# A change to a kernel

A Trainium2 kernel in raw Bass. Each change is traced through the code before it is run; then its result is given, and at the end why.

## The inputs

From the reference program:

~~~python
D_MODEL = 1024
BATCH = 1
SEQ = 1024
DEPTH = 2
DEC_BATCH = 8
DEC_SEQ = 16
PAST_LEN = 2048
CHUNK = 64
N_MIXERS = 2
N_CONV_LAYERS = (DEPTH + 1) // 2
N_HGRN_LAYERS = DEPTH // 2
CONV_K = 31
HG_HEADS = 8
HG_DK = D_MODEL // HG_HEADS
HG_DV = D_MODEL // HG_HEADS
HG_BLOCK = 16
D_FF = 2816
FFN_K = 3
EPS = 1e-6
kernel_name = 'hybrid_conformer_hgrn2_stream_step'
_drawn_inputs = setup_inputs
def setup_inputs(seed: int = 0) -> dict:
    key = jax.random.key(seed)
    ks = iter(jax.random.split(key, 32))
    def nrm(shape, scale):
        return jax.random.normal(next(ks), shape, jnp.float32) * scale
    D, F = D_MODEL, D_FF
    NC, NH = N_CONV_LAYERS, N_HGRN_LAYERS
    return {
        'x_prompt': nrm((BATCH, SEQ, D), 1.0),
        'x_sample': nrm((DEC_BATCH, DEC_SEQ, D), 1.0),
        'cache_conv': nrm((NC, DEC_BATCH, CONV_K - 1, D), 0.5),
        'state_hgrn': nrm((NH, DEC_BATCH, HG_HEADS, HG_DK, HG_DV), 0.5),
        'cache_ffn': nrm((DEPTH, DEC_BATCH, FFN_K - 1, 2 * F), 1.0),
        'norm_mix_w': 1.0 + nrm((DEPTH, D), 0.02),
        'norm_ffn_w': 1.0 + nrm((DEPTH, D), 0.02),
        'norm_final_w': 1.0 + nrm((D,), 0.02),
        'cv_w_pw1': nrm((NC, D, 2 * D), D ** -0.5),
        'cv_b_pw1': nrm((NC, 2 * D), 0.02),
        'cv_w_dw': nrm((NC, CONV_K, D), CONV_K ** -0.5),
        'cv_b_dw': nrm((NC, D), 0.02),
        'cv_ln_g': 1.0 + nrm((NC, D), 0.02),
        'cv_ln_b': nrm((NC, D), 0.02),
        'cv_w_pw2': nrm((NC, D, D), D ** -0.5),
        'cv_b_pw2': nrm((NC, D), 0.02),
        'hg_w_in': nrm((NH, D, 4 * D), D ** -0.5),
        'hg_lb_logits': nrm((NH, D), 0.5),
        'hg_norm_w': 1.0 + nrm((NH, D), 0.02),
        'hg_w_o': nrm((NH, D, D), D ** -0.5),
        'ff_w_up': nrm((DEPTH, D, 2 * F), D ** -0.5),
        'ff_b_up': nrm((DEPTH, 2 * F), 0.02),
        'ff_w_dw': nrm((DEPTH, FFN_K, 2 * F), FFN_K ** -0.5),
        'ff_b_dw': nrm((DEPTH, 2 * F), 0.02),
        'ff_w_down': nrm((DEPTH, F, D), F ** -0.5),
        'ff_b_down': nrm((DEPTH, D), 0.02),
    }
def setup_inputs(seed=0):
    import zlib
    import numpy as np
    out = dict(_drawn_inputs(seed))
    spreads = {}
    factors = {'norm_final_w': 8.2,
     'cv_ln_g': 2.974,
     'cv_ln_b': 3.327,
     'hg_norm_w': 22.359,
     'cv_b_pw2': 2.715,
     'ff_b_dw': 3.55,
     'ff_b_down': 2.781}
    for name, (base, spread) in spreads.items():
        noise = np.random.default_rng([zlib.crc32(name.encode()), seed]).standard_normal(out[name].shape)
        drawn = base * np.exp(spread * noise) if base else spread * noise
        out[name] = __import__('jax').numpy.asarray(drawn.astype(out[name].dtype))
    for name, factor in factors.items():
        out[name] = (out[name] * factor).astype(out[name].dtype)
    return out
~~~

## The kernel

This version passes the check below. Parts that the changes do not touch are left out, as marked.

~~~python
from contextlib import ExitStack
import concourse.bass as bass
from concourse import mybir
ALU = mybir.AluOpType
ACT = mybir.ActivationFunctionType
F32 = mybir.dt.float32
F32R = mybir.dt.float32r
U8 = mybir.dt.uint8
P = 128
D = 1024
SEQ = 1024
NB, NS = 8, 16
# ... lines 13 to 20 left out
FT = FF // P
# ... lines 22 to 93 left out
    at = 0 if i == 0 and half == 0 else 6 * (i // 2) + (2 * (i % 2) + 1 if half else 2 if i % 2 else -2)
    return (D_F1 if layer else D_F0) + at
def down_stored(layer, x):
    j, half = divmod(x, 2)
# ... lines 98 to 110 left out
class Count:
    def __init__(self, sem):
        self.sem, self.n, self.i, self.per = sem, 0, 0, 0
    def inc(self, ins):
        self.n += 1
        return ins.then_inc(self.sem, 1)
# ... lines 117 to 124 left out
def build(nc, d_w, d_x, d_par, d_taps, d_ffp, d_fhist, d_chist, d_state, d_const, d_mask,
          o_y, o_convp, o_convs, o_hgp, o_hgs, o_ffn):
    with ExitStack() as ctx:
        def sb(name, shape, dt=F32):
            return ctx.enter_context(nc.sbuf_tensor(name, shape, dt))
        def sem(name):
            return ctx.enter_context(nc.semaphore(name))
# ... lines 132 to 147 left out
        def over(name, at, shape, dt=F32):
# ... lines 149 to 152 left out
        X_AT, XH_AT, W_AT = 0, KD * T, 3 * KD * T
# ... lines 154 to 165 left out
        U = over("U", XH_AT + U_AT, [P, 2, 2 + SEQ + NB * (2 + NS)])
# ... lines 167 to 176 left out
        HGA = sb("HGA", [P, ARENA_F])
        at = [0]
# ... lines 179 to 197 left out
        at[0] = squares_at
        CSQ = cut(3, T, of=HGA)
        CACC = WT_FLAT[:, 2 * BLK * SW:2 * BLK * SW + T]
        at[0] = 4 * T
# ... lines 202 to 208 left out
        at[0] = 3 * T
        DIAG = cut(T)
        at[0] = XB_LOW
        FFP = cut(2 * FT, 5)
        NEGB = cut(2 * FT)
        CB = cut(2 * FT)
        at[0] = 2 * (ARENA_F // 2) - 2 * T
        assert XB_LOW + 7 * 2 * FT <= at[0]
        FHIST = HGA[:, at[0]:at[0] + 4 * FT * NB].rearrange("p (a b) -> p a b", a=2 * FT)
        UOUT = HGA[:, at[0] + T:at[0] + T + 2 * FT * (2 + 2 * NB)].rearrange("p (a b) -> p a b", a=2 * FT)
        SQ_IN, ACC_IN = cut(1, T), cut(T)
        at[0] = 10 * T
        SQ = cut(2, T)
        ACC = cut(T)
        at[0] = 0
# ... lines 224 to 292 left out
        PS, MB = BANKS[:, 0:2 * NCH, :], BANKS[:, 2 * NCH:8, :]
        SMALL_AT = (NCH * 512, 2 * NCH * 512)
        FLAT = BANKS.rearrange("p b w -> p (b w)")
        def ps(n):
            return PS[:, (n % 2) * NCH:(n % 2 + 1) * NCH, 0:CW]
        def ps_bank(n, c):
            return PS[:, (n % 2) * NCH + c, 0:CW]
        def pieces(v):
            return v.rearrange("p (c w) -> p c w", c=NCH)
        def big_place(what, h):
            p = 1 if (what, h) == ("Q", 0) else 0
            return PS[:, p * NCH:(p + 1) * NCH, 0:CW]
        def small(what):
            p = small_place(what)
            return FLAT[:, SMALL_AT[p]:SMALL_AT[p] + (SEQ if p else T)]
        SUM_ORDER = (2, 0, 1)
        def sums_of(c):
            return BANKS[:, 2, 0:CW] if c == 2 else MB[:, c, 0:CW]
        STREAM_SUMS = FLAT[:, SMALL_AT[0] + T:SMALL_AT[0] + T + P]
        def chunk(what, c):
            return small(what)[:, c * P:(c + 1) * P]
        def ps_prompt(n):
            return (PS[:, (n % 2) * NCH:(n % 2) * NCH + 2, 0:CW], ps_bank(n, 2)[:, 0:LAST_PROMPT])
        def ps_streams(n):
            return ps_bank(n, 2)[:, LAST_PROMPT:CW].rearrange("p (b s) -> p b s", b=NB)
        raw_ld = [sem("raw_ld0"), sem("raw_ld1")]
        w_hi = sem("w_hi")
        w_split = sem("w_split")
        ps_full = sem("ps_full")
        ps_free = [sem("ps_free0"), sem("ps_free1")]
        mb_full = sem("mb_full")
        mb_free = sem("mb_free")
        x_in = [sem(f"x_in{m}") for m in range(KD)]
        const_in = sem("const_in")
        hist_in = [sem(f"hist_in{b}") for b in range(3)]
        cache_out = [sem(f"cache_out{b}") for b in range(3)]
        glu_free = [sem(f"glu_free{b}") for b in range(3)]
        taps_in, wp_zero, wp_rdy, wp_out = sem("taps_in"), sem("wp_zero"), sem("wp_rdy"), sem("wp_out")
        wt_zero, wt_in = sem("wt_zero"), sem("wt_in")
        xt_rdy, bt_rdy, bt_free, str_rdy = sem("xt_rdy"), sem("bt_rdy"), sem("bt_free"), sem("str_rdy")
        last_conv, taps_done = sem("last_conv"), sem("taps_done")
        mg_rdy = sem("mg_rdy")
        fpar_in = sem("fpar_in")
        ffn_out = sem("ffn_out")
        state_in, state_out = sem("state_in"), sem("state_out")
        mask_in = sem("mask_in")
        outs = sem("outs")
        eps_rdy = sem("eps_rdy")
        lb_in, lb_exp = sem("lb_in"), sem("lb_exp")
        dv = sem("dv")
        av = sem("av")
        x_hi = sem("x_hi")
        x_lo = sem("x_lo")
        x_used = sem("x_used")
        sq_rdy = sem("sq_rdy")
        sq_add = sem("sq_add")
        glu_sig = sem("glu_sig")
        glu_done = sem("glu_done")
        yc_rdy = sem("yc_rdy")
        ysq_rdy = sem("ysq_rdy")
        pair_rdy = sem("pair_rdy")
        msum = sem("msum")
        mean_full, stmp_rdy, ln_out, ln_hi_pool = sem("mean_full"), sem("stmp_rdy"), sem("ln_out"), sem("ln_hi_pool")
        yn_rdy = sem("yn_rdy")
        var_full, root_rdy, spread_full = sem("var_full"), sem("root_rdy"), sem("spread_full")
        ln_hi, ln_lo = sem("ln_hi"), sem("ln_lo")
        gate_read = sem("gate_read")
        yd_rdy = sem("yd_rdy")
        tab_rdy = sem("tab_rdy")
        tap_done = sem("tap_done")
        ca_done = sem("ca_done")
        silu_done = sem("silu_done")
        g_rdy = sem("g_rdy")
        g_hi = sem("g_hi")
        g_lo = sem("g_lo")
        a_full, a_free = sem("a_full"), sem("a_free")
        bank_read = sem("bank_read")
        up_raw = [sem("up_raw0"), sem("up_raw1")]
        op_sum, op_hi, op_lo = sem("op_sum"), sem("op_hi"), sem("op_lo")
        xb_y, xb_sum, xb_hi, xb_lo = sem("xb_y"), sem("xb_sum"), sem("xb_hi"), sem("xb_lo")
# ... lines 373 to 378 stand in the diff
        kept, o_rdy = sem("kept"), sem("o_rdy")
        f_sig = sem("f_sig")
        gate_silu = sem("gate_silu")
        vm_rdy = sem("vm_rdy")
        kq = sem("kq")
        osq_rdy = sem("osq_rdy")
        norm_rdy = sem("norm_rdy")
        y_rdy = sem("y_rdy")
        last_bank, last_add, sq_near, acc_rdy, last_sq = [sem(n) for n in (
            "last_bank", "last_add", "sq_near", "acc_rdy", "last_sq")]
        fin_sums, fin_root, fin_diag, fin_spread, fin_twice, fin_copy = [sem(n) for n in (
            "fin_sums", "fin_root", "fin_diag", "fin_spread", "fin_twice", "fin_copy")]
        x_scaled, y_pool = sem("x_scaled"), sem("y_pool")
        def third(k):
            return slice(k * CW, (k + 1) * CW)
        def lin(i, per, c):
            return i * per + c if per else c
        def full(eng, n, i=0, per=0):
            eng.wait_ge(ps_full, lin(i, per, n + 1))
        def emptied(eng, n, i=0, per=0):
            eng.wait_ge(ps_free[n % 2], lin(i, per // 2, n // 2 + 1))
        def full_small(eng, what, h):
            eng.wait_ge(s_full, small_no(what, h) + 1)
        def emptied_small(eng, what, h):
            eng.wait_ge(s_free[small_place(what)], small_rank(what, h) + 1)
        def full_big(eng, what, h):
            eng.wait_ge(a_full, big_no(what, h) + 1)
        def emptied_big(eng, what, h):
            eng.wait_ge(a_free, big_no(what, h) + 1)
        def unit_tile(u):
            def ffn(x, t0):
                return t0 + 4 * x + 3
            if u < U_PW2:
                return pw1_tile("GV"[u % 2], u // 2)
            if u < U_F0:
                return T_PW2 + u - U_PW2
            if u < U_HG:
                return ffn(u - U_F0, T_F0)
            if u < U_F1:
                assert u >= U_WO, u
                return T_HG + u - U_WO
            return ffn(u - U_F1, T_F1)
        def blocks(eng, c):
            for q in range(4):
                own = slice(q * BLK, (q + 1) * BLK)
                for t in range(2):
                    taps = bass.AP(WPD.tensor, (c * P + q * BLK) * WPAD + (1 - t) * BLK,
                                   [[1, BLK], [WPAD, BLK], [1, BLK]])
                    eng.dma_start(WT[own, :, t, own], taps).then_inc(wt_in, 16)
        block = ctx.enter_context(nc.Block())
        @block.sync
        def _(sp):
            def load(u, s):
                sp.dma_start(WRAW[:, s, :], d_w[u]).then_inc(raw_ld[s], 16)
            sp.dma_start(X[:, 0, :], d_x[0]).then_inc(x_in[0], 16)
            load(0, 0)
            for m in range(1, KD):
                sp.dma_start(X[:, m, :], d_x[m]).then_inc(x_in[m], 16)
                if m == 3:
                    load(1, 1)
            def ffn(layer, u0):
                def up_load(i):
                    if i == 0:
                        sp.wait_ge(x_used, layer * (KD - 1) + 2)
                    elif i == 1:
                        sp.wait_ge(xb_lo, low_no(layer, *LAST_LOW))
                        sp.wait_ge(res_kept[2], 32 * (layer + 1))
                    else:
                        sp.wait_ge(op_lo, PRODUCTS * (layer * FT + i - 1))
                    for a in range(2):
                        sp.dma_start(RAW[i % 2][:, a, :], d_w[up_stored(layer, i, a)]).then_inc(up_raw[i % 2], 16)
                def down_load(x):
                    u = u0 + x
                    sp.dma_start(WRAW[:, u % 2, :], d_w[down_stored(layer, x)]).then_inc(raw_ld[u % 2], 16)
                def x_again(m):
                    sp.wait_ge(res_kept[m // 2], 32 * (layer + 1))
                    sp.dma_start(regained(m), XKEPT[m]).then_inc(x_back[m], 16)
                def done(s):
                    sp.wait_ge(up_done, PRODUCTS * (layer * FT + FT - 1) + s + 1)
                for i in range(FT):
# ... lines 459 to 642 left out
        def _(pe):
# ... lines 644 to 752 left out
            def convolved(c, g0=0, g1=BLK):
# ... lines 754 to 758 left out
                for g in range(g0, g1):
# ... lines 760 to 763 left out
                    for t in range(2):
                        blocks_of = XT[t][:, g, :].rearrange("p (r b) -> p r b", r=1).broadcast_to([P, times, COLS])
# ... lines 766 to 824 left out
                big(pw1_tile("V", c), U_PW1 + 2 * c + 1, between=with_conv(c - 1) if c - 1 in TOEPLITZ else None)
# ... lines 826 to 925 left out
                            ins = nc.tensor.matmul(big_place("V", 0)[:, c, :], w, x[:, k, third(c)],
                                                   start=(k == 0 and q == 0), stop=(k == KD - 1 and q == 2))
# ... lines 928 to 1171 left out
        def _(act):
# ... lines 1173 to 1198 left out
            def streams(c):
                return GLUS[c % 3][:, PW:].rearrange("p (b s) -> p b s", b=NB)
            def history_in(c):
# ... lines 1202 to 1204 left out
                act.dma_start(streams(c)[:, :, 0:HIST], d_chist[c]).then_inc(hist_in[c % 3], 16)
# ... lines 1206 to 1211 left out
            def history_out(c):
                act.wait_ge(glu_done, c + 1)
                act.dma_start(o_convs[c], streams(c)[:, :, NS:NS + HIST]).then_inc(cache_out[c % 3], 16)
# ... lines 1215 to 1221 left out
            def by_blocks(c):
# ... lines 1223 to 1227 left out
                for t in range(NCH):
# ... lines 1229 to 1231 left out
                    ins = A(by_group[:, g0:g1, :], PS[:, n % 2 * NCH + t, 0:(g1 - g0) * COLS]
                            .rearrange("p (g b) -> p g b", b=COLS), ACT.Copy)
# ... lines 1234 to 1238 left out
            def new_streams(c):
                act.wait_ge(stmp_rdy, TOEPLITZ.index(c) + 1)
                A(X[:, c, SEQ:T].rearrange("p (b s) -> p b s", b=NB), STMP[:, :, 0:NS], ACT.Copy).then_inc(str_rdy, 1)
# ... lines 1242 to 1293 left out
            for c in range(NCH):
                for k in range(KD):
# ... lines 1296 to 1298 left out
                    if k % 2 == 0:
                        act.wait_ge(ln_out, KD * c + k + 1)
                        A(XH[:, k, third(c)], x, ACT.Copy).then_inc(ln_hi, 1)
# ... lines 1302 to 1306 left out
            def ffn(layer, t0, m0, q0, gain, late):
# ... lines 1308 to 1329 left out
                    elif s == B21:
                        ins = A(out, half(2 * p + 1, 0), ACT.Identity, scale=PAR[:, gain, 2 * p + 1:2 * p + 2])
                    elif s == B22:
                        act.wait_ge(xb_y, layer * PAIRS + p + 1)
                        ins = A(out, whole(s, p), ACT.Identity)
                    else:
                        act.wait_ge(xb_sum, sum_no(layer, s, p))
                        ins = A(out, whole(s, p), ACT.Identity, scale=g) if s == T1 else A(out, whole(s, p), ACT.Identity)
                    ins.then_inc(xb_hi, 1)
                def cast(i, s):
                    gi = layer * FT + i
                    r = PRODUCTS * gi + s
                    if i == 0 and s < RING:
                        act.wait_ge(w_split, U_F1 if layer else U_F0)
                        if s in (0, 5):
                            full(act, t0 - 2)
                        elif s in (2, 3):
                            full(act, t0 - 1)
                    else:
                        act.wait_ge(up_done, r - RING + 1)
                    if s in (B11, B21, T4):
                        act.wait_ge(up_raw[i % 2], 32 * (gi // 2 + 1))
                        source = raw(i, 1, 1) if s == T4 else raw(i, 0, s)
                    else:
                        n, t = {NT2: (2, 1), T1: (1, 0), NT3: (4, 1), B22: (3, 0)}[s]
                        act.wait_ge(op_sum, 4 * gi + n)
                        source = tmp(t)
                    A(op(r)[:, 0], source, ACT.Copy).then_inc(op_hi, 1)
                xf = x_final(t0)
                xf(0)
                act.dma_start(FFP, d_ffp[layer]).then_inc(fpar_in, 16)
                for p in range(2):
                    if p:
                        xf(2)
                    keep(2 * p)
                    square(2 * p)
                    high(B11, p)
                    xf(2 * p + 1)
                    keep(2 * p + 1)
                    square(2 * p + 1)
                    high(B21, p)
                    scaled(p)
                    for s in (NT2, T1, NT3, B22, T4):
                        high(s, p)
                for m in (4, 5):
                    xf(m)
                    keep(m)
                    square(m)
                scaled(2)
                for s in (T1, NT2, B22):
                    high(s, 2)
                xf(6)
                keep(6)
                square(6)
                for s in (NT3, B11, T4, B21):
                    high(s, 2)
                high(B11, 3)
                cast(0, 0)
                cast(0, 1)
                xf(7)
                scaled(3)
                high(B21, 3)
                square(7)
                cast(0, 2)
                cast(0, 3)
                for s in (T1, NT2, NT3, T4, B22):
                    high(s, 3)
                keep(7)
                A(RSTD[:, 0:1], EPSC, ACT.Sqrt)
                act.wait_ge(sq_add, q0 + KD)
                act.dma_start(FHIST, d_fhist[layer]).then_inc(hist_ld, 16)
                def roots():
                    for n, c in enumerate(SUM_ORDER):
                        act.wait_ge(mb_full, m0 + n + 1)
                        A(RSTD[:, third(c)], sums_of(c), ACT.Sqrt, bias=EPSC, scale=1.0 / D).then_inc(mb_free, 1)
                def streams(half):
                    return U[:, half, 2 + SEQ:].rearrange("p (b s) -> p b s", b=NB)[:, :, 2:]
                def first_half(i, s, half):
                    A(U[:, half, 2:2 + HALF], region(i, s), ACT.Copy).then_inc(read_a, 1)
                def second_half(i, s, half):
# ... lines 1410 to 1416 stand in the diff
                    else:
                        act.wait_ge(a_rdy, gi + 1)
                    if gi:
                        act.wait_ge(g_rdy, gi)
                        if half == 0:
                            act.wait_ge(g_kept, 32 * gi)
                    A(C[:, half, :], U[:, half, 2:EXT], ACT.Identity, bias=CB[:, at:at + 1],
                      scale=FFP[:, at, FW2:FW2 + 1]).then_inc(tap_done, 1)
                    bias = FFP[:, at, FBU:FBU + 1]
                    A(UOUT[:, at, 0:2], U[:, half, SEQ:SEQ + 2], ACT.Identity, bias=bias)
                    ac.inc(A(UOUT[:, at, 2:].rearrange("p (b s) -> p b s", b=NB),
                             U[:, half, 2 + SEQ:].rearrange("p (b s) -> p b s", b=NB)[:, :, NS:NS + 2],
                             ACT.Identity, bias=bias))
                def silu(i):
                    act.wait_ge(ca_done, layer * FT + i + 1)
                    A(C[:, 0, :], C[:, 0, :], ACT.Silu).then_inc(silu_done, 1)
                def spill(i):
                    act.wait_ge(g_rdy, layer * FT + i + 1)
                    act.dma_start(GKEPT[layer, i, :, 0:SEQ], C[:, 0, 0:SEQ]).then_inc(g_kept, 16)
                    act.dma_start(GKEPT[layer, i, :, SEQ:T], GS[:]).then_inc(g_kept, 16)
                def done(i, s):
                    act.wait_ge(up_done, PRODUCTS * (layer * FT + i) + s + 1)
                def load_gates(j):
                    act.dma_start(GR[:], GKEPT[layer, 2 * j:2 * j + 2].rearrange("g p t -> p g t")).then_inc(g_in, 16)
                def gates_high(j):
                    n = layer * FGROUPS + j
                    act.wait_ge(g_in, 16 * (n + 1))
                    if j < 2:
                        done(FT - 1, B21 if j == 0 else NT3)
                    else:
                        full(act, t0 + KD * (j - 1) - 1)
                    A(GHL[j % 2][:, 0], GR[:], ACT.Copy).then_inc(g_hi, 1)
# ... lines 1449 to 1455 stand in the diff
                    if i:
                        tap(i - 1, 0)
                        tap(i - 1, 1)
                    done(i, B11)
# ... lines 1460 to 1465 stand in the diff
                    cast(i, 6)
                    if i:
                        silu(i - 1)
                    if i < FT - 1:
                        cast(i + 1, 0)
                    else:
                        load_gates(0)
                    done(i, NT2)
                    second_half(i, NT2, 0)
                    if i == 0:
                        roots()
                    if i < FT - 1:
                        cast(i + 1, 1)
                    else:
                        gates_high(0)
                    done(i, T1)
# ... lines 1482 to 1487 stand in the diff
                        for s in range(2, RING):
                            cast(i + 1, s)
                act.wait_ge(g_lo, layer * FGROUPS + 1)
                load_gates(1)
                tap(FT - 1, 0)
                tap(FT - 1, 1)
                silu(FT - 1)
                gates_high(1)
                act.wait_ge(av, ac.now())
                act.dma_start(o_ffn[layer], UOUT).then_inc(ffn_out, 16)
                spill(FT - 1)
                act.wait_ge(g_kept, 32 * FT * (layer + 1))
                for j in range(2, FGROUPS):
                    act.wait_ge(g_lo, layer * FGROUPS + j)
                    load_gates(j)
                    gates_high(j)
            ffn(0, T_F0, M_F0, Q_F0, C_FFN0, 0)
            def x_kept(m):
                x_final(T_HG)(m)
                act.dma_start(XKEPT[m], X[:, m, :]).then_inc(kept, 16)
            split_x(Q_HG, C_MIX1, x_kept)
            act.wait_ge(ffn_out, 16)
            act.dma_start(VM, d_mask).then_inc(mask_in, 16)
            rms(M_HG)
            def load_state(h):
                act.dma_start(SIN, d_state[h]).then_inc(state_in, 16)
            def flat(v):
                return v.rearrange("p c t -> p (c t)")
            def sigmoid_f(h):
                emptied_big(act, "F", h)
                A(FG, FG, ACT.Sigmoid).then_inc(f_sig, 1)
            def tokens(what, h, dst):
                full_small(act, what, h)
                ins = A(flat(dst), small(what), ACT.Copy)
                if what == "VT" and h:
                    ins = stream_root()
                ins.then_inc(s_free[small_place(what)], 1)
            def stream_root():
                return A(OSQ[:, PCH, :], STREAM_SUMS, ACT.Sqrt, bias=EPSC, scale=1.0 / P)
            def root(h):
                full_small(act, "SUM", h)
                if h == HEADS - 1:
                    stream_root()
                A(flat(OSQ)[:, 0:SEQ], small("SUM"), ACT.Sqrt, bias=EPSC, scale=1.0 / P
                  ).then_inc(s_free[small_place("SUM")], 1)
            def gate_of(h):
                emptied_big(act, "G", h)
                A(GATE, GATE, ACT.Silu).then_inc(gate_silu, 1)
            def states_out(h):
                emptied_small(act, "DS", h)
                act.dma_start(o_hgp[h], ST[:, PCH - 1, :]).then_inc(state_out, 16)
                emptied_small(act, "NS", h)
                act.dma_start(o_hgs[h], VM).then_inc(state_out, 16)
            def output_of(h):
                full_small(act, "O", h)
                act.wait_ge(norm_rdy, h)
                A(flat(OSQ), small("O"), ACT.Square).then_inc(osq_rdy, 1)
                if h == 0:
                    act.wait_ge(kept, 16 * KD)
                A(X[:, h, :], small("O"), ACT.Copy).then_inc(s_free[small_place("O")], 1)
            def output_high(k):
                if k == HEADS - 2:
                    act.wait_ge(o_rdy, 1)
                else:
                    act.wait_ge(norm_rdy, k + 1)
                A(XH[:, k, :], X[:, k, :], ACT.Copy).then_inc(x_hi, 1)
            load_state(0)
            sigmoid_f(0)
            for h in range(HEADS):
                if h:
                    root(h - 1)
                tokens("VT", h, VT)
                if h < HEADS - 2:
                    gate_of(h)
                elif h == HEADS - 1:
                    gate_of(h - 1)
                if h + 1 < HEADS:
                    sigmoid_f(h + 1)
                tokens("KT", h, KT)
                if h == HEADS - 1:
# ... lines 1568 to 1604 left out
            for c in range(NCH):
                act.wait_ge(fin_twice, c + 1)
                A(RSTD[:, third(c)], ps_bank(TILES + 1, c), ACT.Copy).then_inc(fin_copy, 1)
# ... lines 1608 to 1614 left out
        def _(dve):
            V = nc.vector
            dc = Count(dv)
            def mine():
                dve.wait_ge(dv, dc.now())
            V.memset(EPSC, EPS).then_inc(eps_rdy, 1)
            V.memset(NEG_MEAN, -1.0 / D)
            for b in range(3):
                V.memset(GLUS[b][:, 0:HIST], 0.0)
                V.memset(GLUS[b][:, SEQ + HIST:PW], 0.0)
                dc.inc(V.memset(GLUS[b][:, PW:].rearrange("p (b s) -> p b s", b=NB)[:, :, HIST + NS:SW], 0.0))
# ... lines 1626 to 1633 left out
            def rstd(m0):
                for c in range(NCH):
                    dve.wait_ge(mb_free, m0 + c + 1)
                    dc.inc(V.reciprocal(RSTD[:, third(c)], RSTD[:, third(c)]))
# ... lines 1638 to 1641 left out
            def scaled_apart(n, prompt, streams):
# ... lines 1643 to 1646 left out
                V.tensor_tensor(streams, ps_streams(n), RSTD[:, SEQ:T].rearrange("p (b s) -> p b s", b=NB),
# ... lines 1648 to 1657 left out
            for c in range(NCH):
                dve.wait_ge(mb_free, M_N0 + c + 1)
                dc.inc(V.reciprocal(RSTD[:, third(c)], RSTD[:, third(c)]))
# ... lines 1661 to 1675 left out
                g_new, s_new, n = glu[:, HIST:HIST + SEQ], g_str[:, :, HIST:HIST + NS], pw1_tile("V", c)
# ... lines 1677 to 1689 left out
            def taps(c, k0, k1):
# ... lines 1691 to 1694 left out
                for k in range(k0, k1):
                    w = TAPS[:, k, c:c + 1]
                    last = k == CONV_K - 1
                    for dst, sums, src in ((xc[:, 0:SEQ] if last else SUMS, SUMS, glu[:, k:k + SEQ]),
                                           (x_str, x_str, g_str[:, :, k:k + NS])):
                        if k == 0:
                            dc.inc(V.tensor_scalar(dst, src, w, None, ALU.mult))
                        else:
                            dve.wait_ge(dv, dc.now() - 1)
                            dc.inc(V.scalar_tensor_tensor(out=dst, in0=src, scalar=w, in1=sums,
# ... lines 1705 to 1709 left out
            def forward(c):
# ... lines 1711 to 1715 left out
                for t in range(2):
# ... lines 1717 to 1720 left out
                    if t == 0:
                        dc.inc(ins)
# ... lines 1723 to 1769 left out
            dc.inc(V.reciprocal(LB, OMLB))
            mine()
            dc.inc(V.tensor_tensor(OMLB, OMLB, LB, ALU.mult))
            mine()
            dc.inc(V.tensor_tensor(LB, OMLB, OMLB, ALU.subtract))
            mine()
            dc.inc(V.tensor_scalar(OMLB, LB, -1.0, 1.0, ALU.mult, ALU.add))
# ... lines 1777 to 1782 left out
            def diagonal(c):
                dve.wait_ge(root_rdy, c + 1)
                r = R9[:, c * NCH:(c + 1) * NCH]
                dc.inc(V.reciprocal(r, r))
                mine()
                V.tensor_tensor(DIAG[:, third(c)].rearrange("p (c t) -> p c t", c=NCH),
                                IDENT.rearrange("p (a t) -> p a t", a=1).broadcast_to([P, NCH, P]),
                                r.rearrange("p (c a) -> p c a", a=1).broadcast_to([P, NCH, P]), ALU.mult
# ... lines 1791 to 1827 left out
            def operands(layer, t0, gain, late, finish):
# ... lines 1829 to 1848 left out
                                                     in1=whole(NT2, p), op0=ALU.mult, op1=ALU.add)
                    else:
                        ins = V.scalar_tensor_tensor(out=out, in0=whole(T1, p) if s == NT2 else half(2 * p, 1),
                                                     scalar=g(2 * p), in1=whole(B22, p),
                                                     op0=ALU.mult, op1=ALU.subtract)
                    ins.then_inc(xb_sum, 1)
                def lower(s, p):
                    dve.wait_ge(xb_hi, high_no(layer, s, p))
                    out, high = xb(s, p)[:, 1, :], xb(s, p)[:, 0, :].bitcast(F32)
                    if s in (B11, B21, T1):
                        m = 2 * p + (s == B21)
                        source = whole(T1, p) if s == T1 else half(m, 0)
                        ins = V.scalar_tensor_tensor(out=out, in0=source, scalar=g(m), in1=high,
                                                     op0=ALU.mult, op1=ALU.subtract)
                    else:
                        ins = V.tensor_tensor(out, whole(s, p), high, ALU.subtract)
                    ins.then_inc(xb_lo, 1)
                def tables():
                    dve.wait_ge(fpar_in, 16 * (layer + 1))
                    def col(k):
                        return FFP[:, :, k:k + 1].rearrange("p a b -> p (a b)")
                    dc.inc(V.tensor_tensor(CB, col(FW0), col(FW1), ALU.add))
                    mine()
                    dc.inc(V.tensor_tensor(CB, CB, col(FW2), ALU.add))
                    mine()
                    dc.inc(V.tensor_tensor(CB, CB, col(FBU), ALU.mult))
                    mine()
                    dc.inc(V.tensor_tensor(CB, CB, col(FBD), ALU.add))
                    dc.inc(V.tensor_scalar(NEGB, col(FBU), -1.0, None, ALU.mult))
                for p in range(2):
                    finish(2 * p)
                    finish(2 * p + 1)
                    summed(T1, p)
                    lower(B11, p)
                    lower(B21, p)
                    summed(NT2, p)
                    summed(NT3, p)
                    summed(T4, p)
                    for s in (NT2, T1, NT3, B22, T4):
                        lower(s, p)
                finish(4)
                finish(5)
                summed(T1, 2)
                summed(NT2, 2)
                lower(T1, 2)
                tables()
                finish(6)
                summed(NT3, 2)
                summed(T4, 2)
                for s in (NT2, NT3, B22, B11):
                    lower(s, 2)
                summed(T1, 3)
                for s in (T4, B21):
                    lower(s, 2)
                lower(B11, 3)
                finish(7)
                summed(NT2, 3)
                lower(B21, 3)
                summed(NT3, 3)
                summed(T4, 3)
                for s in (NT2, T1, NT3, B22, T4):
                    lower(s, 3)
            def finish_pw2(m):
                dve.wait_ge(x_in[m], 32)
                add(T_PW2 + m, m, C_BPW2)
            operands(0, T_F0, C_FFN0, 0, finish_pw2)
            def ffn(layer, t0, m0, bias, hand_over):
                def tables():
                    dve.wait_ge(hist_ld, 16 * (layer + 1))
                    V.tensor_tensor(FHIST, FHIST, FFP[:, :, FBU:FBU + 1].broadcast_to([P, 2 * FT, 2 * NB]),
                                    ALU.subtract).then_inc(tab_rdy, 1)
                    dve.wait_ge(tab_rdy, layer + 1)
                def roots():
                    for n, c in enumerate(SUM_ORDER):
                        dve.wait_ge(mb_free, m0 + n + 1)
                        dc.inc(V.reciprocal(RSTD[:, third(c)], RSTD[:, third(c)]))
                def prompt(half, a=0, b=SEQ):
                    return U[:, half, 2 + a:2 + b]
                def streams(half):
                    return U[:, half, 2 + SEQ:].rearrange("p (b s) -> p b s", b=NB)
# ... lines 1929 to 1939 stand in the diff
                    V.tensor_tensor(new, region(i, s)[:, SEQ - HALF:].rearrange("p (b s) -> p b s", b=NB), new, ALU.add
                                    ).then_inc(read_v, 1)
                def a_first(i):
                    done(i, B21)
                    dve.wait_ge(read_a, 3 * (layer * FT + i) + 1)
                    V.tensor_tensor(prompt(0, 0, HALF), region(i, B21), prompt(0, 0, HALF), ALU.add).then_inc(read_v, 1)
                def v_second(i):
                    done(i, NT3)
                    dve.wait_ge(read_a, 3 * (layer * FT + i) + 3)
                    add_second(i, NT3, 1)
                    if i == 0:
                        mine()
                    dve.wait_ge(read_v, 4 * (layer * FT + i) + 2)
                    V.tensor_tensor(prompt(1, HALF), prompt(1, HALF), RSTD[:, HALF:SEQ], ALU.mult)
                    V.tensor_tensor(streams(1)[:, :, 2:], streams(1)[:, :, 2:], R_STREAMS, ALU.mult)
                def a_second(i):
                    done(i, B22)
                    add_second(i, B22, 0)
                    dve.wait_ge(read_v, 4 * (layer * FT + i) + 3)
                    V.tensor_tensor(prompt(0), prompt(0), RSTD[:, 0:SEQ], ALU.mult)
                    V.tensor_tensor(streams(0)[:, :, 2:], streams(0)[:, :, 2:], R_STREAMS, ALU.mult).then_inc(a_rdy, 1)
                def v_first(i):
                    done(i, T4)
                    V.tensor_tensor(prompt(1, 0, HALF), region(i, T4), RSTD[:, 0:HALF], ALU.mult).then_inc(read_v, 1)
                def tap(i, half, k):
                    at = 2 * i + half
                    dve.wait_ge(tap_done, 2 * (layer * FT + i) + half + 1)
                    return V.scalar_tensor_tensor(out=C[:, half, :], in0=U[:, half, k:k + CE], scalar=FFP[:, at, k:k + 1],
                                                  in1=C[:, half, :], op0=ALU.mult, op1=ALU.add)
                def conv_a(i):
                    dc.inc(tap(i, 0, FW1))
                    mine()
                    tap(i, 0, FW0).then_inc(ca_done, 1)
                def gate(i):
                    dve.wait_ge(silu_done, layer * FT + i + 1)
                    dve.wait_ge(v_done, layer * FT + i + 1)
                    V.tensor_tensor(C[:, 0, 0:SEQ], C[:, 0, 0:SEQ], C[:, 1, 0:SEQ], ALU.mult)
                    V.tensor_tensor(GS[:].rearrange("p (b s) -> p b s", b=NB), tail(0), tail(1), ALU.mult).then_inc(g_rdy, 1)
                def tail(half):
                    return C[:, half, SEQ:].rearrange("p (b s) -> p b s", b=NB)[:, :, 2:]
                def conv_v_first(i):
                    dc.inc(tap(i, 1, FW1))
                def conv_v_second(i):
                    mine()
                    tap(i, 1, FW0).then_inc(v_done, 1)
                def first_adds(m):
                    dve.wait_ge(x_back[m], 16 * (layer + 1))
                    if m == 5:
                        dve.wait_ge(g_kept, 32 * FT * (layer + 1))
                    n = t0 + m
                    full(dve, n)
                    V.tensor_tensor(pieces(X[:, m, :]), ps(n), pieces(regained(m)), ALU.add).then_inc(ps_free[n % 2], 1)
                def gates_low(j):
                    dve.wait_ge(g_hi, layer * FGROUPS + j + 1)
                    V.tensor_tensor(GHL[j % 2][:, 1], GR[:], GHL[j % 2][:, 0].bitcast(F32), ALU.subtract).then_inc(g_lo, 1)
                for i in range(FT):
                    if i:
                        v_first(i - 1)
                        conv_a(i - 1)
                        conv_v_first(i - 1)
                    a_first(i)
# ... lines 2001 to 2010 stand in the diff
                i = FT - 1
                v_first(i)
                conv_a(i)
                first_adds(0)
                conv_v_first(i)
                first_adds(1)
                conv_v_second(i)
                first_adds(2)
                gate(i)
                for m in range(3, KD):
                    first_adds(m)
                    if m == 4:
                        gates_low(1)
                for j in range(1, FGROUPS - 1):
                    for m in range(KD):
                        if m == 2:
                            gates_low(j + 1)
                        add(t0 + KD * j + m, m)
                for m in range(KD if hand_over else KD - 1):
                    add(t0 + FFN_TILES - KD + m, m, bias)
                    if hand_over and m:
                        low(*hand_over, m - 1)
                if hand_over:
                    low(*hand_over, KD - 1)
            ffn(0, T_F0, M_F0, C_BD0, (P_HG, C_MIX1))
            tot, at = {}, 0
            for l in range(1, LEVELS):
                tot[l] = (at, (T if l < STREAM_LEVELS else SEQ) >> l)
                at += tot[l][1]
            def blocks(l):
                if l == 0:
                    return FG.rearrange("p (b h) -> p b h", h=2)
                a, w = tot[l]
                return TOT[:, a:a + w].rearrange("p (b h) -> p b h", h=2)
            def projected(what, h, dst):
                full_big(dve, what, h)
                if what == "G":
                    mine()
                V.tensor_tensor(pieces(dst), big_place(what, h), pieces(RSTD[:]), ALU.mult).then_inc(a_free, 1)
            def forget(h):
                dve.wait_ge(f_sig, h + 1)
                dc.inc(V.tensor_scalar(FG, FG, OMLB[:, h:h + 1], LB[:, h:h + 1], ALU.mult, ALU.add))
            def key(h):
                mine()
                V.tensor_scalar(KRS[h % 2], FG, -1.0, 1.0, ALU.mult, ALU.add).then_inc(kq, 1)
            def totals():
                for l in range(1, LEVELS):
                    if l > 1:
                        mine()
                    b = blocks(l - 1)[:, 0:tot[l][1], :]
                    a, w = tot[l]
                    dc.inc(V.tensor_tensor(TOT[:, a:a + w], b[:, :, 0], b[:, :, 1], ALU.mult))
            def pick(l, h):
                what = f"L{l}"
                n = TCH if l < STREAM_LEVELS else PCH
                if l:
                    emptied_small(dve, f"L{l - 1}", h)
                V.copy_predicated(SC[:, 0:n, :], MASK[:, l:l + 1, :].broadcast_to([P, n, P]),
                                  small(what)[:, 0:n * P].rearrange("p (c t) -> p c t", c=n)
                                  ).then_inc(s_free[small_place(what)], 1)
            def own(h):
                full_small(dve, "L0", h)
                emptied_big(dve, "Q", h)
                V.tensor_tensor(QFS[h % 2], QFS[h % 2], FG, ALU.mult).then_inc(kq, 1)
                pick(0, h)
            def decayed(l, h):
                full_small(dve, f"L{l}", h)
                dve.wait_ge(kq, h * (LEVELS + 1) + l + 1)
                w, m = (T if l < STREAM_LEVELS else SEQ), 1 << (l - 1)
                kr = KRS[h % 2][:, 0:w].rearrange("p (b h m) -> p b h m", h=2, m=m)
                qf = QFS[h % 2][:, 0:w].rearrange("p (b h m) -> p b h m", h=2, m=m)
                b = blocks(l - 1)[:, 0:w >> l, :]
                if l == 1:
                    mine()
                dc.inc(V.tensor_tensor(kr[:, :, 0, :], kr[:, :, 0, :],
                                       b[:, :, 1:2].broadcast_to([P, w >> l, m]), ALU.mult))
                V.tensor_tensor(qf[:, :, 1, :], qf[:, :, 1, :],
                                b[:, :, 0:1].broadcast_to([P, w >> l, m]), ALU.mult).then_inc(kq, 1)
                pick(l, h)
            def inverse(h, c):
# ... lines 2091 to 2095 left out
                dc.inc(V.reciprocal(r, r))
# ... lines 2097 to 2106 left out
            def stream_values(h):
# ... lines 2108 to 2110 left out
                V.tensor_tensor(VM, VT[:, PCH:PCH + 1, :].broadcast_to([P, NB, P]),
                                ROWM.rearrange("p (b a) -> p b a", a=1).broadcast_to([P, NB, P]), ALU.mult
                                ).then_inc(vm_rdy, 1)
            def states(h):
                full_small(dve, "DS", h)
                a, w = tot[LEVELS - 1]
                for c in range(PCH):
# ... lines 2118 to 2124 left out
                    if c < PCH - 1:
                        dc.inc(ins)
                ins.then_inc(s_free[small_place("DS")], 1)
            def stream_states(h):
# ... lines 2129 to 2132 left out
                dc.inc(V.tensor_tensor(VM, SIN, decay.broadcast_to([P, NB, P]), ALU.mult))
# ... lines 2134 to 2141 left out
            dc.inc(V.tensor_copy(MASK, VM))
            for c in range(NCH):
                dve.wait_ge(mb_free, M_HG + c + 1)
                dc.inc(V.reciprocal(RSTD[:, third(c)], RSTD[:, third(c)]))
# ... lines 2146 to 2151 left out
            dc.inc(V.memset(SC, 0.0))
# ... lines 2153 to 2156 left out
            for h in range(HEADS):
                if h:
                    totals()
                if 0 < h < HEADS - 1:
                    dc.inc(gated(h - 1))
# ... lines 2162 to 2206 left out
            dc.inc(gated(HEADS - 1))
# ... lines 2208 to 2227 left out
            def fin_diagonal(c):
                dve.wait_ge(fin_root, c + 1)
                r = R9[:, c * NCH:(c + 1) * NCH]
                dc.inc(V.reciprocal(r, r))
                mine()
                V.tensor_tensor(FDIAG[:, third(c)].rearrange("p (c t) -> p c t", c=NCH),
                                IDENT.rearrange("p (a t) -> p a t", a=1).broadcast_to([P, NCH, P]),
                                r.rearrange("p (c a) -> p c a", a=1).broadcast_to([P, NCH, P]), ALU.mult
# ... lines 2236 to 2341 left out
~~~

## The check

Each version is built for the chip and then run in the instruction-level simulator with its race detector on. The run must end, and the outputs must be finite and agree with the reference within bounds. A version can fail by a data race, a semaphore race, a deadlock, NaN or inf, wrong values, a read of memory that it has not written, or a refusal by the build. The simulator fills memory that was never written with NaN and refuses most reads of bytes that still belong to an earlier tile.

## Change 1, to the kernel above

~~~diff
--- before.py
+++ after.py
@@ -373,6 +373,7 @@
         up_done, read_a, read_v = sem("up_done"), sem("read_a"), sem("read_v")
         res_kept = [sem(f"res_kept{p}") for p in range(PAIRS)]
         x_back = [sem(f"x_back{m}") for m in range(KD)]
+        u_begun = sem("u_begun")
         a_rdy, v_done = sem("a_rdy"), sem("v_done")
         hist_ld, g_kept, g_in = sem("hist_ld"), sem("g_kept"), sem("g_in")
         s_full, s_free = sem("s_full"), [sem("s_free0"), sem("s_free1")]
@@ -1410,7 +1411,13 @@
                     A(U[:, half, 2 + HALF:2 + SEQ], region(i, s)[:, 0:SEQ - HALF], ACT.Copy)
                     A(streams(half), region(i, s)[:, SEQ - HALF:].rearrange("p (b s) -> p b s", b=NB), ACT.Copy
                       ).then_inc(read_a, 1)
+                def history(i, half):
+                    at = 2 * i + half
+                    A(U[:, half, 0:2], NEGB[:, at:at + 1].broadcast_to([P, 2]), ACT.Copy)
+                    A(U[:, half, 2 + SEQ:].rearrange("p (b s) -> p b s", b=NB)[:, :, 0:2],
+                      FHIST[:, at, :].rearrange("p (b s) -> p b s", b=NB), ACT.Copy).then_inc(u_begun, 1)
                 def tap(i, half):
+                    act.wait_ge(u_begun, 2 * (layer * FT + i) + half + 1)
                     gi, at = layer * FT + i, 2 * i + half
                     if half:
                         act.wait_ge(read_v, 4 * gi + 4)
@@ -1449,7 +1456,6 @@
                 for i in range(FT):
                     gi = layer * FT + i
                     if i == 1:
-                        act.wait_ge(tab_rdy, layer + 1)
                         act.wait_ge(xb_lo, low_no(layer, *LAST_LOW))
                         act.wait_ge(res_kept[2], 32 * (layer + 1))
                         act.wait_ge(res_kept[3], 32 * (layer + 1))
@@ -1460,6 +1466,8 @@
                     if gi:
                         act.wait_ge(ca_done, gi)
                     first_half(i, B11, 0)
+                    if i:
+                        history(i, 0)
                     if i == 0:
                         for s in (4, 5):
                             cast(0, s)
@@ -1482,6 +1490,10 @@
                     if gi:
                         act.wait_ge(v_done, gi)
                     second_half(i, T1, 1)
+                    if i == 0:
+                        act.wait_ge(tab_rdy, layer + 1)
+                        history(0, 0)
+                    history(i, 1)
                     if i:
                         spill(i - 1)
                     if i < FT - 1:
@@ -1929,11 +1941,6 @@
                 R_STREAMS = RSTD[:, SEQ:T].rearrange("p (b s) -> p b s", b=NB)
                 def done(i, s):
                     dve.wait_ge(up_done, PRODUCTS * (layer * FT + i) + s + 1)
-                def history(i):
-                    for half in range(2):
-                        at = 2 * i + half
-                        V.tensor_copy(U[:, half, 0:2], NEGB[:, at:at + 1].broadcast_to([P, 2]))
-                        dc.inc(V.tensor_copy(streams(half)[:, :, 0:2], FHIST[:, at, :].rearrange("p (b s) -> p b s", b=NB)))
                 def add_second(i, s, half):
                     new = streams(half)[:, :, 2:]
                     V.tensor_tensor(prompt(half, HALF), region(i, s)[:, 0:SEQ - HALF], prompt(half, HALF), ALU.add)
@@ -2001,10 +2008,8 @@
                     if i:
                         conv_v_second(i - 1)
                         gate(i - 1)
-                        history(i)
                     else:
                         tables()
-                        history(0)
                         roots()
                     v_second(i)
                     a_second(i)
~~~

### Trace

1. The hunks in order.
- Declarations: `u_begun = sem("u_begun")` is added.
- ACT: a new `history(i, half)` writes U[:, half, 0:2] from NEGB and the first two columns of each stream from FHIST, raising `u_begun`. `tap` gains a wait on `u_begun` at 2*(layer*FT+i)+half+1.
- ACT loop: the `tab_rdy` wait at i == 1 goes.
- ACT loop: `if i: history(i, 0)` comes after `first_half(i, B11, 0)`.
- ACT loop: after `second_half(i, T1, 1)`, a `tab_rdy` wait and `history(0, 0)` when i == 0, then `history(i, 1)` always.
- DVE: its `history` and both calls go, with two `dc.inc` per trip.

2. Operands. U and FHIST are SBUF fp32 by the default dtype of `over` and `sb`. FHIST is 4·FT·NB wide split by 2·FT, so FHIST[:, at, :] is 16 elements, viewed as 8×2. The destination is 8 streams × 2 columns. NEGB[:, at:at+1] broadcast to [P, 2] matches U[:, half, 0:2]. These are the shapes the removed DVE copies used. ScalarE reads and writes SBUF, and `ACT.Copy` through `A` is already used on such views. No PSUM is involved.

3. Semaphore budget. The printed list gives roughly 138 semaphores, so the new one makes about 139. The Trainium skill gives 256 per NeuronCore, of which some are reserved, which leaves room for one more.

4. Are NEGB and FHIST ready when ACT reads them? DVE writes NEGB in the `tables()` of `operands`, and FHIST in the `tables()` of `ffn`, which ends `.then_inc(tab_rdy, 1)`. The VectorE queue is strict FIFO, and that function later waits on `tab_rdy` itself. ACT waits `tab_rdy >= layer + 1` before `history(0, 0)`. The two NEGB instructions come before the increment, with intervening work such as `finish(6)`. At i >= 1 the wait has already passed. CB, read by `tap` as bias, was covered by the wait at i == 1; the new place is earlier in ACT's program. Nothing is lost there.

5. Counts on `u_begun`. Layer 0, trip 0: `history(0,0)` makes 1, `history(0,1)` makes 2. Trip 1 calls `tap(0,0)`, wanting 1, and `tap(0,1)`, wanting 2, before `history(1,0)` makes 3. Trip 10: `tap(9,0)` wants 19 and `tap(9,1)` wants 20; 20 were raised by the end of trip 9. With FT = 22, the taps after the loop want 43 and 44, and 44 have been raised. Layer 1 begins at 44: gi = 22, `history(0,0)` makes 45, and `tap(0,0)` wants 45. The only raiser and the only waiter is ACT, so every value has one meaning.

6. Could ACT overwrite history that DVE still reads? Readers of half 0 are `tap(i-1, 0, FW1)` and `FW0` in `conv_a`, the second after `mine()` and raising `ca_done`. ACT runs `act.wait_ge(ca_done, gi)` before `first_half` and so before `history(i, 0)`. Trip 1 wants 1, which `conv_a(0)` raises; trip 21 wants 21. Half 1 is read by `conv_v_first` and `conv_v_second`, the latter after `mine()` and raising `v_done`. ACT waits `v_done >= gi` before `second_half(i, T1, 1)` and so before `history(i, 1)`. In layer 1 trip 0, gi = 22, so both waits apply to `history(0, 0)` and `history(0, 1)` too. Those lines cover all the DVE reads.

7. Do the readers of trip i see the new history? ACT's `tap` reads U[:, half, 2:EXT], including the stream history, after its `u_begun` wait. DVE taps read U[:, half, k:k+CE], including U[:, half, 0:2], and wait `tap_done`, raised by that ACT tap. The prompt copy in `history` carries no increment, but it precedes the copy that raises `u_begun` on strict-FIFO ScalarE, and the ACT tap follows both. DVE therefore needs no wait of its own.

8. Can the new writes collide with DVE at work on U? `add_second` and the RSTD products touch `prompt`, which starts at column 2, and `streams(half)[:, :, 2:]`. History touches columns 0:2 and stream columns 0:2. During trip 0, `a_second(0)` may overlap `history(0, 0)` in time, but the elements are disjoint though interleaved. Formerly DVE history and ACT `second_half` interleaved in the same columns. UOUT reads stream columns 16 and 17, also apart.

9. U lies over the XH area, so the first write to it in a layer needs the old contents finished. The removed DVE `history(0)` followed `a_first(0)`, which does `done(0, B21)`, and `tables()`. The new one follows `done(0, T1)` and `tab_rdy`, which DVE raises after `operands` and `a_first(0)`. It is strictly later than the old place.

10. Does the early `tab_rdy` wait close a cycle? DVE reaches `tables()` after `a_first(0)`: it needs `up_done` for B21, `read_a` 1 and `hist_ld`. ACT issued the FHIST load before the loop and raised `read_a` in `first_half`. DVE's `roots()` needs `mb_free`, raised by ACT's `roots()` after NT2, ahead of this wait. The casts held behind it, `cast(1, 2)` and on, are not needed by `tables()`. No cycle forms.

11. Removed `dc.inc` calls: `mine()` uses `dc.now()`, counted as the code is written, so later thresholds shrink with them. `if i == 0: mine()` in `v_second` still waits for the three reciprocals of `roots()`, the last incs before it.

12. Reuse of NEGB and FHIST. In layer 1 the FHIST DMA is issued from ACT, and issue order alone would not prove the reads over. ACT's own `tap(FT-1, 1)` waited for 44, so they had completed. DVE's rewriting of NEGB and the HGRN arena come after waits on `tap_done` that follow those taps. `load_gates(0)` and `gates_high(0)` run before `history(21, 1)`; their placement is left out. In the old code DVE's `history(21)` was not ordered against them either, since ACT's last DVE-raised wait there was `ca_done` from before it, so a shared byte would have raced already.

13. Ranking: no fault was found. The riskiest new access is `history(i, 1)` over U[:, 1, 0:2] and the stream heads while DVE finishes the previous trip's V taps; `act.wait_ge(v_done, gi)` closes it. The deadlock suspicion at trip 0 closes on DVE's `tables()` needing of ACT only what stands before the `tab_rdy` wait. The same values reach the same columns, so the forecast is a pass.

Verdict before the run: it passes the check (chance of passing: 90 in 100).

### Result

The version passed the check. It also gave the right result on a Trainium2 chip.

## Why change 1 passed

A near version failed with a data race:

~~~text
RaceCondition: Single-core race (core 0)
READ(U) without proper synchronization with prior op WRITE(U) which is Activation instruction #774, but this READ is only synchronized with Activation instructions through #772.
Prior Instruction I-22096 : ACT Activation out=[dt.float32@U_set+2196:[[2340, 128], [18, 8], [1, 2]]] in=[dt.float32@HGA_set+16048:[[17664, 128], [1, 16]], 0, 1, 0] func=ActivationFunctionType.Copy 
[cut]
~~~

From that version to this one:

~~~diff
--- before.py
+++ after.py
@@ -374,4 +374,5 @@
         res_kept = [sem(f"res_kept{p}") for p in range(PAIRS)]
         x_back = [sem(f"x_back{m}") for m in range(KD)]
+        u_begun = sem("u_begun")
         a_rdy, v_done = sem("a_rdy"), sem("v_done")
         hist_ld, g_kept, g_in = sem("hist_ld"), sem("g_kept"), sem("g_in")
@@ -1415,6 +1416,7 @@
                     A(U[:, half, 0:2], NEGB[:, at:at + 1].broadcast_to([P, 2]), ACT.Copy)
                     A(U[:, half, 2 + SEQ:].rearrange("p (b s) -> p b s", b=NB)[:, :, 0:2],
-                      FHIST[:, at, :].rearrange("p (b s) -> p b s", b=NB), ACT.Copy)
+                      FHIST[:, at, :].rearrange("p (b s) -> p b s", b=NB), ACT.Copy).then_inc(u_begun, 1)
                 def tap(i, half):
+                    act.wait_ge(u_begun, 2 * (layer * FT + i) + half + 1)
                     gi, at = layer * FT + i, 2 * i + half
                     if half:
~~~

The easiest place to break is inside ACT itself. `history` writes the stream heads of U, and ACT's later `tap` reads `U[:, half, 2:EXT]`. `act.wait_ge(u_begun, 2 * (layer * FT + i) + half + 1)` orders the two; the increment sits on the FHIST copy.

The near version lacks only that semaphore, increment and wait. Its message names the write: U offset 2196 = 1170 + 2 + 1024, the stream part of half 1. HGA offset 16048 is 688 past FHIST's start, 17664 − 2304 = 15360, and 688 = 43 × 16, so `at` is 43: half 1 of the last trip, i = 21. The reader is cut from the message. Likely it is ACT's `tap(21, 1)`, whose `read_v` wait reaches back through `read_a` to #772, the end of `second_half`; #774 lies after it. A DVE tap is less likely, because it waits on `tap_done`.

The deciding rule follows from the message together with the repair, whose only added wait stands in ACT's `tap`: in this check, issue order on ACT does not order a read after an earlier ACT write. The kernel before the change wrote these columns on DVE, and ACT's waits on later DVE increments covered them. The Trainium skill measures a stale same-engine read on VectorE and for a ScalarE accumulator result; no chip run of the near version is shown.

The trace in hindsight. The forecast was right. Steps 5 and 7 decided it: the `u_begun` counts, recounted at 1, 2, 19, 20, 43, 44 and 45, and the `tap` read placed after that wait.

Step 4, "The two NEGB instructions": only one instruction in `tables()` writes NEGB. Step 8, "interleaved in the same columns": `history` writes columns 0:2, while `second_half` writes from column 2 on in each stream.

Step 13 named `v_done` as the main guard; the near run shows `u_begun` is also indispensable. Step 12 rested on left-out placement of GR and GHL, and its claim that a shared byte "would have raced already" was a guess. The pass settles that doubt and the deadlock doubt of step 10 for this check.

To carry over. When a write moves onto the engine that also reads it, check for a semaphore increment on that write or on a later compute instruction of that engine and a wait on it before the read, or an explicit drain between the two, and test the last trip, where waits made for other work may no longer cover it.
